# A change to a kernel

A Trainium2 kernel in raw Bass. Each change is traced through the code before it is run; then its result is given, and at the end why.

## The inputs

From the reference program:

~~~python
D_MODEL = 1024
BATCH = 1
SEQ = 512
DEPTH = 1
A_HEADS = 4
A_QK_DIM = 64
A_V_DIM = 128
A_WIDTH = A_HEADS * A_V_DIM
B_WIDTH = 512
B_CONV = 3
C_HEADDIM = 64
C_WIDTH = 512
C_HEADS = C_WIDTH // C_HEADDIM
C_GROUPS = 2
C_HPG = C_HEADS // C_GROUPS
C_STATE = 128
C_CONV = 4
C_CONV_CH = C_WIDTH + 2 * C_GROUPS * C_STATE
DT_MIN = 1e-3
DT_MAX = 1e-1
D_HEADS = 4
D_HEAD_DIM = 128
D_WIDTH = D_HEADS * D_HEAD_DIM
Q_BLOCK = 128
N_BRANCH = 4
BRANCH_WIDTH = 512
CHUNK = 64
D_FF = 2816
FFN_CONV = 3
EPS = 1e-6
NEG = -1e30
SPLITS = (A_HEADS * A_QK_DIM, A_HEADS * A_QK_DIM, A_WIDTH, A_WIDTH, A_HEADS, A_HEADS,
          B_WIDTH, B_WIDTH, B_WIDTH,
          C_WIDTH, C_CONV_CH, C_HEADS,
          D_WIDTH, D_WIDTH, D_WIDTH,
          N_BRANCH * D_MODEL)
P_IN = sum(SPLITS)
SPLIT_POINTS = tuple(int(v) for v in np.cumsum(SPLITS)[:-1])
kernel_name = 'hybrid_gated_mlstm_shortconv_ssd_stickbreak'
_drawn_inputs = setup_inputs
def setup_inputs(seed: int = 0) -> dict:
    key = jax.random.key(seed)
    ks = jax.random.split(key, 22)
    f32 = jnp.float32
    def nrm(k, shape, scale):
        return jax.random.normal(k, shape, f32) * scale
    def gain(k, shape):
        return 1.0 + 0.1 * jax.random.normal(k, shape, f32)
    dt0 = jnp.exp(jax.random.uniform(ks[9], (DEPTH, C_HEADS), f32, math.log(DT_MIN), math.log(DT_MAX)))
    return {
        'x': nrm(ks[0], (BATCH, SEQ, D_MODEL), 1.0),
        'mix_norm_g': gain(ks[1], (DEPTH, D_MODEL)),
        'w_in': nrm(ks[2], (DEPTH, D_MODEL, P_IN), D_MODEL ** -0.5),
        'a_igate_b': nrm(ks[3], (DEPTH, A_HEADS), 0.1),
        'a_fgate_b': jnp.linspace(3.0, 6.0, A_HEADS, dtype=f32)[None, :] + nrm(ks[4], (DEPTH, A_HEADS), 0.1),
        'a_norm_g': gain(ks[5], (DEPTH, A_WIDTH)),
        'b_conv_w': nrm(ks[6], (DEPTH, B_CONV, B_WIDTH), B_CONV ** -0.5),
        'c_conv_w': nrm(ks[7], (DEPTH, C_CONV, C_CONV_CH), C_CONV ** -0.5),
        'c_conv_b': nrm(ks[8], (DEPTH, C_CONV_CH), 0.02),
        'c_dt_bias': jnp.log(jnp.expm1(dt0)),
        'c_a_log': jnp.log(jax.random.uniform(ks[10], (DEPTH, C_HEADS), f32, 1.0, 16.0)),
        'c_d_skip': gain(ks[11], (DEPTH, C_HEADS)),
        'c_norm_g': gain(ks[12], (DEPTH, C_WIDTH)),
        'w_lift': nrm(ks[13], (DEPTH, N_BRANCH, BRANCH_WIDTH, D_MODEL), BRANCH_WIDTH ** -0.5),
        'w_out': nrm(ks[14], (DEPTH, D_MODEL, D_MODEL), D_MODEL ** -0.5),
        'ffn_norm_g': gain(ks[15], (DEPTH, D_MODEL)),
        'w_up': nrm(ks[16], (DEPTH, D_MODEL, 2 * D_FF), D_MODEL ** -0.5),
        'ffn_conv_w': nrm(ks[17], (DEPTH, FFN_CONV, 2 * D_FF), FFN_CONV ** -0.5),
        'ffn_conv_b': nrm(ks[18], (DEPTH, 2 * D_FF), 0.02),
        'w_down': nrm(ks[19], (DEPTH, D_FF, D_MODEL), D_FF ** -0.5),
        'final_norm_g': gain(ks[20], (D_MODEL,)),
    }
def setup_inputs(seed=0):
    import zlib
    import numpy as np
    out = dict(_drawn_inputs(seed))
    spreads = {}
    factors = {'a_igate_b': 8.0, 'c_conv_b': 5.022, 'ffn_conv_b': 4.88}
    for name, (base, spread) in spreads.items():
        noise = np.random.default_rng([zlib.crc32(name.encode()), seed]).standard_normal(out[name].shape)
        drawn = base * np.exp(spread * noise) if base else spread * noise
        out[name] = jnp.asarray(drawn.astype(out[name].dtype))
    for name, factor in factors.items():
        out[name] = (out[name] * factor).astype(out[name].dtype)
    return out
~~~

## The kernel

This version passes the check below. Parts that the changes do not touch are left out, as marked.

~~~python
from contextlib import ExitStack
import numpy as np
import concourse.bass as bass
from concourse import mybir
ALU = mybir.AluOpType
ACT = mybir.ActivationFunctionType
F32 = mybir.dt.float32
F32R = mybir.dt.float32r
P = 128
T = 512
D = 1024
KD = D // P
FF = 2816
NFF = FF // P
NB = T // P
BLK_W = [T - P * j for j in range(NB)]
BLK_O = [sum(BLK_W[:j]) for j in range(NB)]
PACK = sum(BLK_W)
EPS = 1e-6
NEG = -1e30
LINE = 512
NCOL = 4
SLICE = [(0, 256), (256, 512), (512, 1024)]
SLICE_OF = [0, 0, 1, 1, 2, 2, 2, 2]
A_HEADS, C_HEADS, D_HEADS = 4, 8, 4
A_SCALE = 64 ** -0.5
D_SCALE = 128 ** -0.5
U_DQ, U_DK, U_DV = 0, 4, 8
U_SMALL = 12
U_AQ, U_AK, U_AV, U_AO = 13, 15, 17, 21
U_XBC, U_GL_D, U_Z, U_B = 25, 33, 45, 49
U_GL_A, U_GL_B, U_GL_C = 61, 73, 85
U_OUT = 97
U_UP = U_OUT + KD
U_DOWN = U_UP + 2 * NFF
RING = 4
HALF = D // 2
N_PLAIN = 6
N_PAIR = (NFF - N_PLAIN) // 2
N_LOAD = U_DOWN + N_PLAIN
PRODUCTS = ("P1", "P5", "P6", "P3", "P7", "P2", "P4")
U_OF = {n: N_LOAD + 4 * q for q, n in enumerate(PRODUCTS)}
GL = {U_GL_D: 0, U_GL_A: 1, U_GL_B: 0, U_GL_C: 1}
D_AT = [12 + 4 * h for h in range(D_HEADS)]
A_AT = [33 + 4 * h for h in range(A_HEADS)]
A_PAIR = [A_AT[0], A_AT[2] - 1]
C_T = 52
C_AT = [C_T + 2 + 5 * (h // 2) + 2 * (h % 2) for h in range(C_HEADS)]
C_Y = [C_AT[2 * p + 1] + 2 for p in range(4)]
C_SQ = C_Y[3] + 2
V_MIX, V_FFN, V_FIN, V_AG = 0, 8, 16, 24
V_BCW, V_CCW, V_CCB, V_CNG, V_DSK = 28, 40, 72, 80, 84
V_FCW = 88
N_VEC = V_FCW + 4 * 2 * NFF
def front_tiles():
    made = {}
    for u in range(U_OUT):
        n, who = 1, "dve"
        if u in (U_DV, U_DV + 1, U_DV + 2, U_AV, U_AV + 2):
            n = 0
        elif u == U_DV + 3:
            n = 4
        elif u in (U_AV + 1, U_AV + 3):
            n = 2
        elif U_AO <= u < U_AO + 4 or U_Z <= u < U_Z + 4:
            who = "act"
        for g in GL:
# ... lines 68 to 71 left out
def build(nc, w_stream, w_quad, xT, vecs, rowsm, finrow, out_tok):
# ... lines 73 to 81 left out
    PEEL = 4
# ... lines 83 to 89 left out
    UPS = 2 * NFF - PEEL
    def gb(o):
        return (GB + X[1:] + X[:1])[bank_of[o]]
    ctx = ExitStack()
    base = 16512
    def at(name, shape, dt, offset):
        return nc.alloc_sbuf_tensor_at(name, shape, dt, offset=offset)
    class Map:
        def __init__(self, offset):
            self.at = offset
        def put(self, name, shape, dt=F32):
            size = 4 * int(np.prod(shape[1:]))
            t = at(name, shape, dt, self.at)
            self.at += (size + 31) // 32 * 32
            return t
    m = Map(base)
    raw = m.put("raw", [P, RING, 1024])
    w_hi = m.put("w_hi", [P, RING, 1024], F32R)
    w_lo = m.put("w_lo", [P, RING, 1024], F32R)
# ... lines 109 to 185 left out
    TURNED = g.at
    def quarter(name, dt=F32):
        return g.put(name, [P, N_PAIR, 2 * P], dt)
    A11_AT = g.at
    a11_hi, a11_lo = quarter("a11_hi", F32R), quarter("a11_lo", F32R)
    a12_hi, a12_lo = quarter("a12_hi", F32R), quarter("a12_lo", F32R)
    A22_AT = g.at
    a22, a5, s2, s4 = (quarter(n) for n in ("a22", "a5", "s2", "s4"))
    assert g.at <= Y1 - 3 * 4 * T
    g.at = Y1 - 3 * 4 * T
    f_sq = g.put("f_sq", [P, T])
    f_ac = g.put("f_ac", [P, T])
    f_rs = g.put("f_rs", [P, T])
    XN_LO = base + 3 * RING * 4096 + KD * 4 * T
    S3_AT = XN_LO + 4 * 4 * T
    s3 = at("s3", [P, N_PAIR, 2 * P], F32, S3_AT)
    QB = N_PAIR * 2 * P * 4
    def low(name, offset):
        return at(name, [P, N_PAIR, 2 * P], F32R, offset)
    h5, h2, h4, h3, h22 = (low(n, o) for n, o in (("h5", XN_LO), ("h2", F0 + 5 * 4 * T), ("h4", A11_AT),
                                                  ("h3", A11_AT + QB), ("h22", XN_LO)))
    l22, l5, l2, l4 = (low(n, A22_AT + q * QB) for q, n in enumerate(("l22", "l5", "l2", "l4")))
    l3 = low("l3", S3_AT)
    wr = at("wr", [P, RING, 1024], F32, Y1)
    wr2 = at("wr2", [P, RING, 1024], F32, F0 + 5 * 4 * T + QB)
    assert F0 + 5 * 4 * T + QB + 16384 <= A11_AT
    SPLIT = [(a5, h5, l5), (s2, h2, l2), (s4, h4, l4), (s3, h3, l3), (a22, h22, l22)]
    x1 = at("x1", [P, KD, T], F32, C0 + 5 * 4 * T)
    assert TURNED + KD * 4 * T <= C0 + 5 * 4 * T
    x2 = at("x2", [P, NB, D], F32, base + 3 * RING * 4096)
    fin_bc = at("fin_bc", [P, D], F32, F0 + 2 * 4 * T)
    x1_turned = at("x1_turned", [P, KD, T], F32, TURNED)
    xg, st = f_cv[:, 0, :, :], f_ac
    GB = [ctx.enter_context(nc.psum_tensor(f"gb{i}", [P, T], F32)) for i in range(4)]
    X = [ctx.enter_context(nc.psum_tensor(f"xb{i}", [P, T], F32)) for i in range(4)]
    DOWN_PS = X + [GB[(TILES0 + BANK0 + q) % 4] for q in range(4)]
    Q11, Q12, Q21, Q22 = range(4)
    PLAIN_ORDER = (0, 1, 4, 5, 2, 3, 6, 7)
    T_ADDS = [(Q12, "P5"), (Q22, "P6"), (Q12, "P7"), (Q21, "P4")]
    STAGE = [(t, j) for t in range(3) for j in range(RING)]
    for j in range(RING):
        STAGE += [(3, j), ("P2", j)]
    STAGE_AT = {item: N_LOAD + g for g, item in enumerate(STAGE)}
    B_PS, A_PS, C_PS = DOWN_PS[0:2], DOWN_PS[2:4], DOWN_PS[4:6]
    OPERAND = {"P1": (a11_hi, a11_lo, B_PS), "P5": (h5, l5, C_PS), "P6": (h2, l2, B_PS), "P3": (h4, l4, C_PS),
               "P7": (h3, l3, B_PS), "P2": (a12_hi, a12_lo, A_PS), "P4": (h22, l22, B_PS)}
    scr = nc.dram_tensor("scr_rows", [8, T], F32).ap()
    scr_x = nc.dram_tensor("scr_x", [T, D], F32).ap()
    scr_a = nc.dram_tensor("scr_a", [8, PACK], F32).ap()
    names = """raw0 raw1 raw2 raw3 x0 x1 x2 x3 x4 x5 x6 x7 head0_0 head1_0 head0_1 head1_1 head0_2 head1_2 head_hi head_lo vec_loaded vec_rest rsm_loaded built filled masks masks_r
        hi_ready lo_ready unit_done psum_read_dve psum_read_act act_own dve_own
        wr_in0 wr_in1 wr_in2 wr_in3 wr2_in0 wr2_in1 wr2_in2 wr2_in3
        xg_hi xg_ready n1_sqr n1_acc n1_sum n1_rstd n1_xn n1_hi xn_ready
        merged_put merged_hi merged_ready
        dv_done d_scores d_masked d_soft_in d_soft d_sp_hi d_sp_lo d_suffix d_expo d_weights d_out d_hi d_lo
        g_sel g_sum g_split g_log g_rows g_en g_trans g_cols rows_out a_out
        a_nm a_en a_arg a_dec a_scores a_shared a_kept a_w a_wsum a_whi a_wlo a_sqhi a_sqlo a_numden a_h a_sq a_sum a_rstd a_y a_hi a_lo
        b_hi b_lo x_tap z_made
        c_trans c_xdt c_cb c_cbm c_abc c_arg c_dec c_w c_y c_z c_sq c_acc c_sum c_rstd c_fin c_hi c_lo
        x_again x1_turned x1_out x1_back fin_loaded wo_hi wo_xg_ready wo_sq wo_acc n2_sum n2_rstd
        f_tap f_tap1 f_conv f_silu f_h f_hi f_lo f_a5 f_s2 f_a22 s_hi s_lo t_added s_read o_part o_half o_add0 o_add1 o_sq o_gain o_rstd o_fin0 o_fin1
        out_stored""".split()
    S = {n: ctx.enter_context(nc.semaphore(n)) for n in names}
    block = ctx.enter_context(nc.Block())
    def fh(h):
        return slice(h * HALF, h * HALF + HALF)
    def gain(v, k):
        return vec[:, v + k:v + k + 1]
    def mg(k):
        return (y_hi0[:, k, :], y_lo0[:, k, :]) if k < 4 else (xn_hi[:, k, :], xn_lo[:, k, :])
    def x1g(k):
        return (xn_hi[:, k, :], xn_lo[:, k, :]) if k < 4 else (y_hi1[:, k - 4, :], y_lo1[:, k - 4, :])
    def merged_at(s):
        return {U_GL_C + 4: (0, 1), U_GL_C + 7: (2, 3), U_OUT - 1: (4, 5), U_OUT: (6, 7)}.get(s, ())
    def blk(j):
        return slice(BLK_O[j], BLK_O[j] + BLK_W[j])
    def odd_scores(j):
        return (GB[3][:, :], X[3][:, 0:3 * P], X[2][:, 2 * P:T], X[3][:, 3 * P:T])[j]
    def even_scores(j):
        return (X[0][:, :], X[1][:, 0:3 * P], X[2][:, 0:2 * P], X[1][:, 3 * P:T])[j]
    def odd_kept(j):
        return sc_0[:, 0:T] if j == 0 else sc_0[:, T:T + BLK_W[1]] if j == 1 else \
            sc_1[:, BLK_O[j] - BLK_O[2]:BLK_O[j] - BLK_O[2] + BLK_W[j]]
    def diag(j):
        return slice(BLK_O[j], BLK_O[j] + P)
    @block.sync
    def _(sp):
        def head(u, n):
            c = slice(*SLICE[n])
            sp.dma_start(raw[:, u, c], w_stream[u][:, c]).then_inc(S[f"head{u}_{n}"], 16)
        head(0, 0)
        for k in range(KD):
            sp.dma_start(x_in[:, k, :], xT[:, k, :]).then_inc(S[f"x{k}"], 16)
            if k == 0:
                head(1, 0)
            elif k in (2, 3):
                head(0, k - 1)
                head(1, k - 1)
        for r in (2, 3):
            sp.dma_start(raw[:, r, :], w_stream[r]).then_inc(S[f"raw{r}"], 16)
        sp.dma_start(vec[:, V_BCW:], vecs[:, V_BCW:]).then_inc(S["vec_rest"], 16)
        with sp.Fori(1, N_LOAD // RING) as i:
            for r in range(RING):
                sp.wait_ge(S["lo_ready"], RING * i - RING + r + 1)
                sp.dma_start(raw[:, r, :], w_stream[RING * i + r]).then_inc(S[f"raw{r}"], 16)
        for u in range(N_LOAD // RING * RING, N_LOAD):
            sp.wait_ge(S["lo_ready"], u - RING + 1)
            sp.dma_start(raw[:, u % RING, :], w_stream[u]).then_inc(S[f"raw{u % RING}"], 16)
        sp.wait_ge(S["unit_done"], U_DOWN)
        for j in range(RING):
            sp.dma_start(wr[:, j, :], w_quad[Q11, j]).then_inc(S[f"wr_in{j}"], 16)
        def stage(item):
            at_ = STAGE_AT[item]
            if at_ < N_LOAD + RING:
                sp.wait_ge(S["lo_ready"], at_ - RING + 1)
            else:
                t, j = STAGE[at_ - RING - N_LOAD]
                if t == "P2":
                    sp.wait_ge(S["lo_ready"], U_OF["P2"] + j + 1)
                else:
                    sp.wait_ge(S["t_added"], RING * t + j + 1)
            q = Q21 if item[0] == "P2" else T_ADDS[item[0]][0]
            sp.dma_start(raw[:, at_ % RING, :], w_quad[q, item[1]]).then_inc(S[f"raw{at_ % RING}"], 16)
        for item in STAGE[0:RING]:
            stage(item)
        sp.wait_ge(S["unit_done"], U_DOWN + N_PLAIN)
        for j in range(RING):
            sp.dma_start(wr2[:, j, :], w_quad[Q22, j]).then_inc(S[f"wr2_in{j}"], 16)
        for item in STAGE[RING:]:
            stage(item)
        for tt in range(NB):
            sp.wait_ge(S["o_fin0"], tt + 1)
            sp.dma_start(out_tok[:, tt, fh(0)], x2[:, tt, fh(0)]).then_inc(S["out_stored"], 16)
            if tt < NB - 1:
                sp.wait_ge(S["o_fin1"], tt + 1)
                sp.dma_start(out_tok[:, tt, fh(1)], x2[:, tt, fh(1)]).then_inc(S["out_stored"], 16)
        sp.wait_ge(S["out_stored"], 16 * 2 * NB)
    @block.gpsimd
    def _(pool):
        pool.memset(ones[:], 1.0).then_inc(S["built"], 1)
        pool.memset(cst[:, 0:1], 1.0).then_inc(S["built"], 1)
        pool.memset(cst[:, 1:2], EPS).then_inc(S["built"], 1)
        pool.dma_start(rsm[:], rowsm).then_inc(S["rsm_loaded"], 16)
        pool.wait_ge(S["n1_rstd"], 1)
        for k in range(KD):
            pool.tensor_tensor(x_in[:, k, :], x_in[:, k, :], stg[:, 1, :], ALU.mult).then_inc(S["n1_xn"], 1)
        pool.memset(ident[:], 0.0).then_inc(S["filled"], 1)
        pool.memset(tri[:], 1.0).then_inc(S["filled"], 1)
        pool.memset(causal[:], 1.0).then_inc(S["filled"], 1)
        pool.wait_ge(S["filled"], 3)
        pool.affine_select(out=ident[:], in_=ident[:], compare_op=ALU.not_equal, fill=1.0, base=0,
                           pattern=[[-1, P]], channel_multiplier=1).then_inc(S["masks"], 1)
        pool.affine_select(out=tri[:], in_=tri[:], compare_op=ALU.is_ge, fill=0.0, base=0,
                           pattern=[[-1, P]], channel_multiplier=1).then_inc(S["masks"], 1)
        pool.affine_select(out=causal[:], in_=causal[:], compare_op=ALU.is_ge, fill=0.0, base=0,
                           pattern=[[1, P]], channel_multiplier=-1).then_inc(S["masks"], 1)
# ... lines 342 to 379 left out
    def _(pe):
        def gemm(out, r, c0, rhs, ks, kk0=0, kstep=1, first=True, last_=True):
            for n, k in enumerate(ks):
                lo, hi = c0 + n * P, c0 + n * P + P
                for q, (w, x) in enumerate(((w_hi, 0), (w_hi, 1), (w_lo, 0))):
                    ins = pe.matmul(out, w[:, r, lo:hi], rhs(k)[x], start=(first and n == 0 and q == 0),
                                    stop=(last_ and n == len(ks) - 1 and q == 2))
            return ins
        def xn(k):
            return xn_hi[:, k, :], xn_lo[:, k, :]
        def xg(k):
            return y_hi[k // 4][:, k % 4, :], y_lo[k // 4][:, k % 4, :]
        def bank_free(o):
            before = [p for p in range(o) if bank_of[p] == bank_of[o]]
            if before:
                who, n = order[before[-1]]
                pe.wait_ge(S[f"psum_read_{who}"], n)
        def unit(u):
            o = first_tile[u]
            n = made[u][0]
            pe.wait_ge(S["lo_ready"], u + 1)
            if U_DV <= u < U_DV + 4:
                part = u - U_DV
# ... lines 403 to 431 left out
            if gl and (u - gl[0]) % 3 == 2:
                s = GL[gl[0]]
                def yk(k):
                    return y_hi[s][:, k, :], y_lo[s][:, k, :]
                for q in range(2):
                    ins = gemm(gb(o + q)[:, :], u % RING, q * T, yk, range(4))
            elif u == U_SMALL:
                for n in range(KD // NCOL):
                    for c in range(NCOL):
# ... lines 441 to 451 left out
        def head(u, k, w, x, first, last_):
            return pe.matmul(GB[u][:, :], w[:, u, k * P:k * P + P], xg(k)[x], start=first, stop=last_)
        for k in range(KD):
# ... lines 455 to 459 left out
            for u in (0, 1):
                pe.wait_ge(*((S["lo_ready"], u + 1) if n == 2 else (S["head_lo"], 2 * n + u + 1)))
                head(u, k, w_lo, 0, False, False)
            pe.wait_ge(S["xg_ready"], k + 1)
# ... lines 464 to 466 left out
        for u in range(U_OUT):
# ... lines 468 to 477 left out
            if u == 3:
                pe.wait_ge(S["lo_ready"], u + 1)
                gemm(GB[u][:, :], u, 0, xg, range(4), last_=False)
                pe.wait_ge(S["n1_acc"], 1)
# ... lines 482 to 519 left out
            if u - 3 in D_AT:
# ... lines 521 to 524 left out
                for j in range(NB):
                    for jj in range(j, NB):
                        for part in (sp_hi, sp_lo):
                            ins = pe.matmul(X[j][:, P * (jj - j):BLK_W[j]], (tri_r if jj == j else ones_r)[:],
                                            part[:, blk(jj)], start=(jj == j and part is sp_hi),
                                            stop=(jj == NB - 1 and part is sp_lo), skip_group_check=True)
                    ins.then_inc(S["d_suffix"], 1)
            if u in A_PAIR:
# ... lines 533 to 602 left out
        for u in range(U_OUT, U_UP):
            pe.wait_ge(S["lo_ready"], u + 1)
            bank_free(first_tile[u])
            for k in range(KD):
# ... lines 607 to 610 left out
        for u in range(U_UP, U_UP + PEEL):
            pe.wait_ge(S["lo_ready"], u + 1)
            bank_free(first_tile[u])
            for k in range(KD):
# ... lines 615 to 621 left out
        with pe.Fori(0, UPS // 4) as i:
            for q in range(4):
                pe.wait_ge(S["lo_ready"], U_UP + PEEL + 4 * i + q + 1)
                pe.wait_ge(S["psum_read_dve"], DVE0 - 3 + 4 * i + q)
                ins = gemm(GB[(TILES0 + BANK0 + q) % 4][:, :], (U_UP + q) % RING, 0, x1g, range(KD))
                ins.then_inc(S["unit_done"], 1)
        def plain(k, n):
            tt, h = n // 2, n % 2
            for q, (x, w) in enumerate(((p_hi, w_hi), (p_hi, w_lo), (p_lo, w_hi))):
                ins = pe.matmul(DOWN_PS[n][:, :], x[:, k, tt * P:tt * P + P], w[:, (U_DOWN + k) % RING, fh(h)],
                                start=(k == 0 and q == 0), stop=(k == N_PLAIN - 1 and q == 2), skip_group_check=True)
            return ins
        for k in range(N_PLAIN):
            pe.wait_ge(S["lo_ready"], U_DOWN + k + 1)
            pe.wait_ge(S["f_lo"], k + 1)
            for n in PLAIN_ORDER:
# ... lines 638 to 643 left out
        def step(name, j, half, tau, first, last_):
            hi_, lo_, ps = OPERAND[name]
            r, p = (U_OF[name] + j) % RING, 2 * j + half
            for q, (x, w) in enumerate(((hi_, w_hi), (hi_, w_lo), (lo_, w_hi))):
                ins = pe.matmul(ps[tau][:, :], x[:, p, tau * P:tau * P + P], w[:, r, fh(half)],
                                start=(first and q == 0), stop=(last_ and q == 2), skip_group_check=True)
            return ins
        pe.wait_ge(S["f_lo"], NFF)
        for name in PRODUCTS:
            if name == "P1":
                pe.wait_ge(S["o_half"], 2)
            elif name == "P5":
                pe.wait_ge(S["o_half"], 4)
                pe.wait_ge(S["s_lo"], 2)
            elif name == "P6":
                pe.wait_ge(S["s_read"], 2)
                pe.wait_ge(S["s_lo"], 4)
            elif name == "P3":
                pe.wait_ge(S["s_read"], 4)
                pe.wait_ge(S["s_lo"], 6)
            elif name == "P7":
                pe.wait_ge(S["s_read"], 6)
                pe.wait_ge(S["s_lo"], 8)
            elif name == "P2":
                pe.wait_ge(S["o_half"], 6)
            else:
                pe.wait_ge(S["o_add1"], 4)
                pe.wait_ge(S["s_lo"], 10)
            fresh = name in ("P1", "P5", "P2")
            if name != "P4":
                for j in range(RING):
                    pe.wait_ge(S["lo_ready"], U_OF[name] + j + 1)
                    for half in range(2):
                        for tau in range(2):
                            ins = step(name, j, half, tau, fresh and j == 0 and half == 0, j == 3 and half == 1)
                    ins.then_inc(S["unit_done"], 1)
            else:
                for tau in range(2):
                    for j in range(RING):
                        if tau == 0:
                            pe.wait_ge(S["lo_ready"], U_OF[name] + j + 1)
                        for half in range(2):
                            ins = step(name, j, half, tau, False, j == 3 and half == 1)
                    ins.then_inc(S["o_part"], 1)
    @block.scalar
    def _(act):
        own = [0]
        EXP_LN, SIGMOID, SILU = "natural_log_exp_and_others", "sigmoid_and_others", "silu_and_others"
        loaded = [None]
        def table(name):
            if loaded[0] != name:
                act.preload_act_table_set(name)
                loaded[0] = name
        def link(ins):
            own[0] = own[0] + 1
            ins.then_inc(S["act_own"], 1)
            act.wait_ge(S["act_own"], own[0])
        def hi(u, r, rep, n=1024):
            act.wait_ge(S[f"raw{r}"], 16 * rep + (0 if r < 2 else 16))
            act.activation(w_hi[:, r, 0:n], raw[:, r, 0:n], ACT.Copy).then_inc(S["hi_ready"], 1)
        def rstd(out, summed, n):
            table(EXP_LN)
            link(act.activation(out, summed, ACT.Ln, bias=cst[:, 1:2], scale=1.0 / n))
            return act.activation(out, out, ACT.Exp, scale=-0.5)
        act.dma_start(vec[:, 0:V_BCW], vecs[:, 0:V_BCW]).then_inc(S["vec_loaded"], 16)
        table(EXP_LN)
        def head(u, n):
            c = slice(*SLICE[n])
            act.wait_ge(S[f"head{u}_{n}"], 16)
            act.activation(w_hi[:, u, c], raw[:, u, c], ACT.Copy)\
                .then_inc(S["hi_ready" if n == 2 else "head_hi"], 1)
        def square(k):
            act.activation(sq1[:, k, :], x_in[:, k, :], ACT.Square).then_inc(S["n1_sqr"], 1)
        head(0, 0)
        act.wait_ge(S["vec_loaded"], 16)
        for k in range(KD):
# ... lines 720 to 722 left out
            if k == 0:
                head(1, 0)
            elif k in (2, 3):
                head(0, k - 1)
                head(1, k - 1)
# ... lines 728 to 732 left out
        def evac(u):
# ... lines 734 to 737 left out
            if U_AO <= u < U_AO + 4:
                table(SIGMOID)
                act.activation(ao[:, u - U_AO, :], ps[:, :], ACT.Sigmoid).then_inc(S["psum_read_act"], 1)
            elif U_Z <= u < U_Z + 4:
                if u == U_Z:
                    act.wait_ge(S["a_scores"], 2)
                    act.wait_ge(S["a_w"], A_HEADS)
                table(SILU)
                act.activation(zy[:, u - U_Z, :], ps[:, :], ACT.Silu).then_inc(S["psum_read_act"], 1)
            elif U_XBC <= u < U_XBC + 8:
                c = u - U_XBC
                if c == 0:
# ... lines 750 to 762 left out
            for g in GL:
                if g <= u < g + 12 and (u - g) % 3 < 2:
# ... lines 765 to 769 left out
                    if 1 <= n < 5:
                        act.wait_ge(S["psum_read_dve"], order[first_tile[U_GL_D + 3 * (n - 1) + 2] + q][1])
                    elif n >= 5:
                        act.wait_ge(S["merged_put"], 2 * (n - 5) + q + 1)
                    act.activation(gate[:, q, :], ps[:, :], ACT.Sigmoid).then_inc(S["psum_read_act"], 1)
# ... lines 775 to 898 left out
        def turn_out(b):
            act.dma_start(scr_x.rearrange("(t j) (k a i) -> a j k t i", j=32, a=4, i=32)[b],
                          x1_turned[32 * b:32 * b + 32, :, :].rearrange("j k (t i) -> j k t i", i=32))\
                .then_inc(S["x1_out"], 16)
# ... lines 903 to 925 left out
        def hi_loop(u, r, i, n=1024):
            act.wait_ge(S["unit_done"], u + 1)
            hi(0, r, i, n)
        def up(i, q, p=None):
            side, half = q % 2, q // 2
            hi_loop(U_UP + PEEL + 4 * i + q, (U_UP + q) % RING, (U_UP + PEEL + q + RING) // RING + i)
# ... lines 932 to 935 left out
            if side == 1:
                act.wait_ge(S["f_conv"], tile)
                act.activation(f_si[:], f_cv[:, half, 0, :], ACT.Silu).then_inc(S["f_silu"], 1)
                act.wait_ge(S["f_h"], pair + 1)
                if p is None:
                    act.activation(p_hi[:, pair, :], f_cv[:, half, 1, :], ACT.Copy).then_inc(S["f_hi"], 1)
                else:
# ... lines 943 to 946 left out
        SOLO = (N_PLAIN - PEEL // 2) // 2
# ... lines 948 to 954 left out
        for u in range(U_DOWN, N_LOAD - RING):
            act.wait_ge(S["unit_done"], u + 1)
            hi(u + RING, u % RING, (u + RING) // RING)
        act.wait_ge(S["f_lo"], NFF)
        act.wait_ge(S["f_a22"], N_PAIR)
        def split_hi(n):
            x, high, _ = SPLIT[n]
            for e in range(2):
                act.activation(high[:, 4 * e:4 * e + 4, :], x[:, 4 * e:4 * e + 4, :], ACT.Copy).then_inc(S["s_hi"], 1)
        def hi_of(name, j):
            u = U_OF[name] + j
            act.wait_ge(S["unit_done"], u - RING + 1)
            if name == "P2":
                at_ = STAGE_AT["P2", j]
                act.wait_ge(S[f"raw{at_ % RING}"], 16 * (at_ // RING) + (0 if at_ % RING < 2 else 16))
                src = raw[:, at_ % RING, :]
            else:
                src = (wr2 if name in ("P3", "P7") else wr)[:, j, :]
                if name == "P1":
                    act.wait_ge(S[f"wr_in{j}"], 16)
                elif name == "P3":
                    act.wait_ge(S[f"wr2_in{j}"], 16)
                else:
                    act.wait_ge(S["t_added"], RING * [n for _, n in T_ADDS].index(name) + j + 1)
            act.activation(w_hi[:, u % RING, :], src, ACT.Copy).then_inc(S["hi_ready"], 1)
        def square_early(tt):
            act.wait_ge(S["o_add1"], tt + 1)
            act.activation(f_sq[:], x2[:, tt, fh(1)], ACT.Square, accum_out=st[:, 4 * tt:4 * tt + 1])\
                .then_inc(S["o_sq"], 1)
            own_sq[0] += 1
            act.wait_ge(S["o_sq"], own_sq[0])
            link(act.activation(st[:, 4 * tt + 2:4 * tt + 3], st[:, 4 * tt:4 * tt + 1], ACT.Identity,
                                bias=cst[:, 1:2], scale=1.0 / D))
        own_sq = [0]
        split_hi(0)
        for name in PRODUCTS:
            if name == "P5":
                split_hi(1)
            elif name == "P6":
                act.wait_ge(S["unit_done"], U_OF["P1"] + RING)
                split_hi(2)
            elif name == "P3":
                split_hi(3)
            elif name == "P2":
                act.wait_ge(S["unit_done"], U_OF["P5"] + RING)
                split_hi(4)
            for j in range(RING):
                hi_of(name, j)
            if name == "P2":
                square_early(0)
                square_early(1)
        table(EXP_LN)
        square_early(2)
        square_early(3)
        for tt in range(NB):
            act.wait_ge(S["o_add0"], tt + 1)
            act.activation(f_sq[:], x2[:, tt, fh(0)], ACT.Square, accum_out=st[:, 4 * tt + 1:4 * tt + 2])\
                .then_inc(S["o_sq"], 1)
            act.wait_ge(S["o_sq"], NB + tt + 1)
            link(act.activation(st[:, 4 * tt + 3:4 * tt + 4], st[:, 4 * tt + 1:4 * tt + 2], ACT.Ln,
                                bias=st[:, 4 * tt + 2:4 * tt + 3], scale=1.0 / D))
            act.activation(st[:, 4 * tt + 3:4 * tt + 4], st[:, 4 * tt + 3:4 * tt + 4], ACT.Exp, scale=-0.5)\
                .then_inc(S["o_rstd"], 1)
            act.wait_ge(S["o_rstd"], tt + 1)
            act.wait_ge(S["o_gain"], tt + 1)
            act.activation(x2[:, tt, fh(1)], xg[:, tt % 2, :], ACT.Identity, scale=st[:, 4 * tt + 3:4 * tt + 4])\
                .then_inc(S["o_fin1"], 1)
        act.wait_ge(S["o_fin1"], NB)
        act.dma_start(out_tok[:, NB - 1, fh(1)], x2[:, NB - 1, fh(1)]).then_inc(S["out_stored"], 16)
    @block.vector
    def _(dve):
        own = [0]
        def link(ins):
            own[0] = own[0] + 1
            ins.then_inc(S["dve_own"], 1)
            dve.wait_ge(S["dve_own"], own[0])
        def lo(u, r, n=1024):
            dve.wait_ge(S["hi_ready"], u + 1)
            dve.tensor_tensor(w_lo[:, r, 0:n], raw[:, r, 0:n], w_hi[:, r, 0:n].bitcast(F32), ALU.subtract)\
                .then_inc(S["lo_ready"], 1)
        def small_gain(u, r):
            dve.wait_ge(S["hi_ready"], u + 1)
            dve.tensor_tensor(w_small[:], raw[:, r, :].rearrange("p (k c) -> p k c", k=KD)[:, :, 0:P // NCOL],
                              vec[:, V_MIX:V_MIX + KD].unsqueeze(2).to_broadcast([P, KD, P // NCOL]), ALU.mult)\
                .then_inc(S["lo_ready"], 1)
        def split_lo(out, x, high):
            return dve.tensor_tensor(out, x, high.bitcast(F32), ALU.subtract)
        def split_gain(out, x, v, k, high):
            return dve.scalar_tensor_tensor(out=out, in0=x, scalar=gain(v, k), in1=high.bitcast(F32),
                                            op0=ALU.mult, op1=ALU.subtract)
        def head(u, n):
            c = slice(*SLICE[n])
            dve.wait_ge(*((S["hi_ready"], u + 1) if n == 2 else (S["head_hi"], 2 * n + u + 1)))
            dve.tensor_tensor(w_lo[:, u, c], raw[:, u, c], w_hi[:, u, c].bitcast(F32), ALU.subtract)\
                .then_inc(S["lo_ready" if n == 2 else "head_lo"], 1)
        head(0, 0)
        head(1, 0)
# ... lines 1052 to 1068 left out
        def evac(u):
# ... lines 1070 to 1074 left out
            def read(ins):
                ins.then_inc(S["psum_read_dve"], 1)
            if u < U_DK:
                if u == 0:
                    dve.wait_ge(S["n1_rstd"], 1)
                read(dve.scalar_tensor_tensor(out=dq[:, u, :], in0=ps[:, :], scalar=D_SCALE, in1=stg[:, 1, :],
                                              op0=ALU.mult, op1=ALU.mult))
            elif u < U_DV:
                read(dve.tensor_tensor(dk[:, u - U_DK, :], ps[:, :], stg[:, 1, :], ALU.mult))
            elif u < U_DV + 4:
                for tb in range(NB):
                    if tb < NB - 1:
# ... lines 1087 to 1089 left out
                    read(dve.tensor_copy(dv[:, tb, :], GB[tb][:, :]))
            elif U_AV <= u < U_AV + 4:
                c = (u - U_AV) // 2
                for q in range(2):
                    read(dve.tensor_copy(av[:, 2 * q:2 * q + 2, 256 * c:256 * c + 256],
                                         gb(o + q)[:, :].rearrange("p (b c) -> p b c", b=2)))
            elif u == U_SMALL:
                read(dve.tensor_copy(g_in[:], ps[:, :]))
            elif U_AQ <= u < U_AK:
                read(dve.tensor_scalar(aq[:, u - U_AQ, :], ps[:, :], A_SCALE, None, ALU.mult))
            elif U_AK <= u < U_AV:
                read(dve.tensor_copy(ak[:, u - U_AK, :], ps[:, :]))
            elif U_XBC <= u < U_XBC + 8:
                c = u - U_XBC
                if c == 0:
# ... lines 1105 to 1114 left out
                read(ins)
            elif U_B <= u < U_B + 12:
                c, what = (u - U_B) // 3, (u - U_B) % 3
                if what == 0:
                    if c == 0:
                        dve.wait_ge(S["a_numden"], 4)
                    read(dve.tensor_copy(stg[:, 0, :], ps[:, :]))
                elif what == 1:
                    if c == 0:
                        dve.wait_ge(S["a_sum"], 4)
# ... lines 1125 to 1130 left out
                    tap = V_BCW + 3 * c
                    link(dve.tensor_scalar(stg[:, 1, :], stg[:, 0, :], vec[:, tap + 2:tap + 3], None, ALU.mult))
                    for back in (1, 2):
                        link(dve.scalar_tensor_tensor(out=stg[:, 1, back:T], in0=stg[:, 0, 0:T - back],
# ... lines 1135 to 1157 left out
        for u in range(U_OUT):
            if u == U_DV + 3:
                evac(u)
            if u + RING == U_SMALL:
                small_gain(u + RING, u % RING)
            elif u < U_OUT - 1:
                lo(u + RING, u % RING)
            else:
                dve.wait_ge(S["unit_done"], u + 1)
            s = u + 1
            if s - 4 in D_AT:
                h = D_AT.index(s - 4)
                for j in range(NB):
                    dve.wait_ge(S["d_suffix"], NB * h + j + 1)
                    ins = dve.tensor_tensor(t0[:, blk(j)], t0[:, blk(j)], X[j][:, 0:BLK_W[j]], ALU.subtract)
                ins.then_inc(S["d_expo"], 1)
            if u != U_DV + 3:
# ... lines 1175 to 1209 left out
            if s == 14:
# ... lines 1211 to 1213 left out
                ps = GB[3]
                link(dve.tensor_scalar(g_i[:], ps[0:4, :], rsm[0:4, 0:1], None, ALU.add))
                link(dve.tensor_scalar(g_x[0:4, :], ps[32:36, :], rsm[0:4, 1:2], -1.0, ALU.add, ALU.mult))
                dve.tensor_scalar(g_x[32:40, :], ps[64:72, :], rsm[32:40, 1:2], None, ALU.add)\
                    .then_inc(S["g_split"], 1)
            if s == 15:
# ... lines 1220 to 1224 left out
            if s == 17:
                link(dve.tensor_tensor(g_row[0:4, :], g_i[:], g_b[0:4, :], ALU.add))
                link(dve.tensor_tensor_scan(g_i[:], g_row[0:4, :], g_row[0:4, :], 0.0, ALU.max, ALU.max))
                link(dve.tensor_scalar(g_b[32:40, :], g_sp[32:40, :], rsm[32:40, 3:4], -1.0, ALU.mult, ALU.mult))
                link(dve.tensor_scalar(g_nm[:, 0, :], g_i[:], -1.0, None, ALU.mult))
                link(dve.tensor_tensor(g_nm[:, 1, :], g_b[0:4, :], g_i[:], ALU.subtract))
                link(dve.tensor_copy(g_row[32:40, :], g_sp[32:40, :]))
            if s == 19:
# ... lines 1233 to 1333 left out
            if s in C_AT:
# ... lines 1335 to 1339 left out
                for j in range(NB):
                    dve.tensor_scalar(tt[:, blk(j)], abc[:, blk(j)], colT[:, j, 64 + h:65 + h], 0.0,
                                      ALU.subtract, ALU.min).then_inc(S["c_arg"], 1)
            if s - 1 in C_AT:
                h = C_AT.index(s - 1)
# ... lines 1345 to 1396 left out
        for q in range(PEEL):
# ... lines 1398 to 1413 left out
            if side == 1:
# ... lines 1415 to 1418 left out
                split_lo(p_lo[:, half, :], w, p_hi[:, half, :]).then_inc(S["f_lo"], 1)
        def up(i, q, p=None):
            side, half = q % 2, q // 2
            tile, pair = PEEL + 4 * i + q, PEEL // 2 + 2 * i + half
# ... lines 1423 to 1433 left out
            if side == 1:
# ... lines 1435 to 1437 left out
                dve.wait_ge(S["f_hi"], pair + 1)
                if p is None:
                    split_lo(p_lo[:, pair, :], w, p_hi[:, pair, :]).then_inc(S["f_lo"], 1)
                elif half == 0:
                    split_lo(a11_lo[:, p, :], w[:, 0:2 * P], a11_hi[:, p, :]).then_inc(S["f_lo"], 1)
                else:
                    dve.wait_ge(S["f_h"], pair + 1)
                    w0 = f_cv[:, 0, 1, :]
                    dve.tensor_tensor(a5[:, p, :], w[:, 2 * P:T], w0[:, 2 * P:T], ALU.subtract).then_inc(S["f_a5"], 1)
                    dve.tensor_tensor(s3[:, p, :], w0[:, 0:2 * P], w0[:, 2 * P:T], ALU.subtract)
                    dve.wait_ge(S["f_a5"], p + 1)
                    dve.scalar_tensor_tensor(out=s2[:, p, :], in0=a5[:, p, :], scalar=-1.0, in1=w0[:, 0:2 * P],
                                             op0=ALU.mult, op1=ALU.subtract).then_inc(S["f_s2"], 1)
                    split_lo(a12_lo[:, p, :], w[:, 0:2 * P], a12_hi[:, p, :])
                    dve.wait_ge(S["f_s2"], p + 1)
                    dve.scalar_tensor_tensor(out=s4[:, p, :], in0=w[:, 0:2 * P], scalar=-1.0, in1=s2[:, p, :],
                                             op0=ALU.mult, op1=ALU.subtract).then_inc(S["f_lo"], 1)
        SOLO = (N_PLAIN - PEEL // 2) // 2
        with dve.Fori(0, SOLO) as i:
            for q in range(4):
                up(i, q)
        dve.wait_ge(S["x1_out"], 16 * NB)
        with dve.Fori(0, N_PAIR) as p:
            for q in range(4):
                up(p + SOLO, q, p)
        for u in range(U_DOWN, N_LOAD - RING):
            lo(u + RING, u % RING)
        def split_low(n):
            x, high, low_ = SPLIT[n]
            for e in range(2):
                dve.wait_ge(S["s_hi"], 2 * n + e + 1)
                split_lo(low_[:, 4 * e:4 * e + 4, :], x[:, 4 * e:4 * e + 4, :], high[:, 4 * e:4 * e + 4, :])\
                    .then_inc(S["s_lo"], 1)
        def source(name, j):
            if name == "P2":
                return raw[:, STAGE_AT["P2", j] % RING, :]
            return (wr2 if name in ("P3", "P7") else wr)[:, j, :]
        def lo_of(name, j):
            u = U_OF[name] + j
            dve.wait_ge(S["hi_ready"], u + 1)
            dve.tensor_tensor(w_lo[:, u % RING, :], source(name, j), w_hi[:, u % RING, :].bitcast(F32), ALU.subtract)\
                .then_inc(S["lo_ready"], 1)
        def add(t, j):
            at_ = STAGE_AT[t, j]
            dve.wait_ge(S[f"raw{at_ % RING}"], 16 * (at_ // RING) + (0 if at_ % RING < 2 else 16))
            tile = source(T_ADDS[t][1], j)
            dve.wait_ge(S["t_added"], RING * t + j)
            dve.tensor_tensor(tile, tile, raw[:, at_ % RING, :], ALU.add).then_inc(S["t_added"], 1)
        def lows(name, t=None):
            if t is None:
                for j in range(RING):
                    lo_of(name, j)
                return
            add(t, 0)
            for j in range(RING):
                if j < RING - 1:
                    add(t, j + 1)
                lo_of(name, j)
        def take(n, tt, h, sign, sem):
            ps = DOWN_PS[n]
            dve.tensor_tensor(x2[:, tt, fh(h)], x2[:, tt, fh(h)], ps[:, :], sign).then_inc(S[sem], 1)
        def plain_read(m):
            n = PLAIN_ORDER[m]
            if m < 2 * NB - 1:
                dve.wait_ge(S["o_part"], m + 1)
            else:
                dve.wait_ge(S["unit_done"], U_DOWN + N_PLAIN)
            take(n, n // 2, n % 2, ALU.add, "o_half")
        def product_read(name, n0, tiles, h, sign, sem, sums):
            dve.wait_ge(S["unit_done"], U_OF[name] + RING)
            dve.wait_ge(*sums)
            for tau in range(2):
                take(n0 + tau, tiles[tau], h, sign, sem)
        def gained(tt):
            dve.wait_ge(S["o_add1"], tt + 1)
            if tt >= 2:
                dve.wait_ge(S["o_fin1"], tt - 1)
            dve.tensor_tensor(xg[:, tt % 2, :], x2[:, tt, fh(1)], fin_bc[:, fh(1)], ALU.mult).then_inc(S["o_gain"], 1)
        B0, A0_, C0_ = 0, 2, 4
        split_low(0)
        for j in range(RING - 1):
            lo_of("P1", j)
        dve.wait_ge(S["x1_back"], 16)
        for m in range(4):
            plain_read(m)
        lo_of("P1", RING - 1)
        for m in range(4, 2 * NB):
            plain_read(m)
        split_low(1)
        lows("P5", 0)
        product_read("P1", B0, (0, 1), 0, ALU.add, "s_read", (S["o_half"], 2 * NB))
        lows("P6", 1)
        split_low(2)
        product_read("P5", C0_, (2, 3), 1, ALU.subtract, "s_read", (S["s_read"], 2))
        lows("P3")
        split_low(3)
        product_read("P6", B0, (0, 1), 1, ALU.subtract, "s_read", (S["s_read"], 4))
        lows("P7", 2)
        product_read("P3", C0_, (0, 1), 1, ALU.subtract, "o_add1", (S["s_read"], 6))
        dve.wait_ge(S["fin_loaded"], 16)
        gained(0)
        gained(1)
        split_low(4)
        lows("P2", 3)
        product_read("P7", B0, (2, 3), 1, ALU.subtract, "o_add1", (S["o_add1"], 2))
        lows("P4")
        product_read("P2", A0_, (0, 1), 0, ALU.add, "o_add0", (S["o_add1"], 4))
        for tt in range(NB):
            if tt >= 2:
                gained(tt)
                dve.wait_ge(S["o_part"], 2 * NB - 1 + tt - 1)
                take(B0 + tt - 2, tt, 0, ALU.add, "o_add0")
            dve.wait_ge(S["o_rstd"], tt + 1)
            dve.scalar_tensor_tensor(out=x2[:, tt, fh(0)], in0=x2[:, tt, fh(0)], scalar=st[:, 4 * tt + 3:4 * tt + 4],
                                     in1=fin_bc[:, fh(0)], op0=ALU.mult, op1=ALU.mult).then_inc(S["o_fin0"], 1)
    ctx.close()
def lay_out(inputs):
    f = {k: np.asarray(v) for k, v in inputs.items()}
    w_in = f["w_in"][0]
    def slabs(w):
        k, n = w.shape
        return np.ascontiguousarray(w.reshape(k // P, P, n).transpose(1, 0, 2)).reshape(P, -1)
    c = np.cumsum([0, 256, 256, 512, 512, 4, 4, 512, 512, 512, 512, 1024, 8, 512, 512, 512, 4096])
    (aq, ak, av, ao, ai, af, bb, bc, bx, cz, cx, cdt, sq, sk, sv, gt) = [w_in[:, c[n]:c[n + 1]] for n in range(16)]
    stream = np.zeros((N_LOAD, P, 1024), np.float32)
    def put(u, w, width=P):
        for n in range(w.shape[1] // width):
            stream[u + n] = slabs(w[:, n * width:(n + 1) * width])
    def put_tokens(u, w):
        for n in range(2):
            s = slabs(w[:, 256 * n:256 * n + 256])
            stream[u + 2 * n], stream[u + 2 * n + 1] = s[:, :1024], s[:, 1024:]
    put(U_DQ, sq); put(U_DK, sk);
    for n in range(4):
        stream[U_DV + n] = slabs(sv[256 * n:256 * n + 256])
    small = np.zeros((D, P), np.float32)
    small[:, 0:4], small[:, 4:8], small[:, 8:16] = ai, af, cdt
    stream[U_SMALL] = slabs(small)
    put(U_AQ, aq); put(U_AK, ak); put_tokens(U_AV, av); put(U_AO, ao)
    put(U_Z, cz); put(U_XBC, cx)
    for n in range(4):
        for q, w in enumerate((bc, bx, bb)):
            stream[U_B + 3 * n + q] = slabs(w[:, n * P:n * P + P])
# ... lines 1581 to 1600 left out
    def cols(v):
        v = v.reshape(-1, v.shape[-1] // P, P)
        return v.transpose(2, 1, 0)
# ... lines 1604 to 1625 left out
def kernel(**inputs):
    import concourse.bacc as bacc
    from concourse.bass_utils import run_bass_kernel_spmd
    nc = bacc.Bacc("TRN2", target_bir_lowering=False, num_devices=1)
    arrays = lay_out(inputs)
    aps = [nc.dram_tensor(n, a.shape, mybir.dt.from_np(a.dtype), kind="ExternalInput").ap()
           for n, a in arrays.items()]
    out = nc.dram_tensor("out_tok", (P, NB, D), F32, kind="ExternalOutput").ap()
    build(nc, *aps, out)
    r = run_bass_kernel_spmd(nc, [arrays], core_ids=[0])
    got = r.results[0]["out_tok"]
    return np.ascontiguousarray(got.transpose(1, 0, 2)).reshape(1, T, D)
~~~

## The check

Each version is built for the chip and then run in the instruction-level simulator with its race detector on. The run must end, and the outputs must be finite and agree with the reference within bounds. A version can fail by a data race, a semaphore race, a deadlock, NaN or inf, wrong values, a read of memory that it has not written, or a refusal by the build. The simulator fills memory that was never written with NaN and refuses most reads of bytes that still belong to an earlier tile. The race detector takes semaphore waits and drains, with what follows from them, as order. Queue order serves between TensorE's matmuls and transposes, except in the row-tile case below; on another engine it does not order a compute instruction's write after an earlier compute instruction's read, whatever the distance. It also counts as data races, when nothing orders them, two engines on one PSUM bank and 32-partition quadrant, reads included; two matmuls from different row tiles of one tiling mode into one bank and quadrant; and two Pool instructions in which different Q7 cores both read or both write the same 16 partitions, the cores being counted from each operand's start partition. A wait on an engine's compute instruction covers its earlier compute instructions. Most reads of SBUF or PSUM bytes last written under another tensor's name are refused, padding included.

## Change 1, to the kernel above

~~~diff
--- before.py
+++ after.py
@@ -222,9 +222,7 @@
     Q11, Q12, Q21, Q22 = range(4)
     PLAIN_ORDER = (0, 1, 4, 5, 2, 3, 6, 7)
     T_ADDS = [(Q12, "P5"), (Q22, "P6"), (Q12, "P7"), (Q21, "P4")]
-    STAGE = [(t, j) for t in range(3) for j in range(RING)]
-    for j in range(RING):
-        STAGE += [(3, j), ("P2", j)]
+    STAGE = [(t, j) for t in (0, 1, 2, "P2") for j in range(RING)]
     STAGE_AT = {item: N_LOAD + g for g, item in enumerate(STAGE)}
     B_PS, A_PS, C_PS = DOWN_PS[0:2], DOWN_PS[2:4], DOWN_PS[4:6]
     OPERAND = {"P1": (a11_hi, a11_lo, B_PS), "P5": (h5, l5, C_PS), "P6": (h2, l2, B_PS), "P3": (h4, l4, C_PS),
@@ -300,10 +298,7 @@
                 sp.wait_ge(S["lo_ready"], at_ - RING + 1)
             else:
                 t, j = STAGE[at_ - RING - N_LOAD]
-                if t == "P2":
-                    sp.wait_ge(S["lo_ready"], U_OF["P2"] + j + 1)
-                else:
-                    sp.wait_ge(S["t_added"], RING * t + j + 1)
+                sp.wait_ge(S["t_added"], RING * t + j + 1)
             q = Q21 if item[0] == "P2" else T_ADDS[item[0]][0]
             sp.dma_start(raw[:, at_ % RING, :], w_quad[q, item[1]]).then_inc(S[f"raw{at_ % RING}"], 16)
         for item in STAGE[0:RING]:
@@ -988,14 +983,12 @@
         own_sq = [0]
         split_hi(0)
         for name in PRODUCTS:
-            if name == "P5":
+            if name == "P6":
+                act.wait_ge(S["unit_done"], U_OF["P1"] + RING)
                 split_hi(1)
-            elif name == "P6":
-                act.wait_ge(S["unit_done"], U_OF["P1"] + RING)
                 split_hi(2)
             elif name == "P3":
                 split_hi(3)
-            elif name == "P2":
                 act.wait_ge(S["unit_done"], U_OF["P5"] + RING)
                 split_hi(4)
             for j in range(RING):
@@ -1478,21 +1471,14 @@
             dve.tensor_tensor(w_lo[:, u % RING, :], source(name, j), w_hi[:, u % RING, :].bitcast(F32), ALU.subtract)\
                 .then_inc(S["lo_ready"], 1)
         def add(t, j):
-            at_ = STAGE_AT[t, j]
-            dve.wait_ge(S[f"raw{at_ % RING}"], 16 * (at_ // RING) + (0 if at_ % RING < 2 else 16))
+            if t < 3:
+                at_ = STAGE_AT[t, j]
+                dve.wait_ge(S[f"raw{at_ % RING}"], 16 * (at_ // RING) + (0 if at_ % RING < 2 else 16))
+            else:
+                at_ = STAGE_AT["P2", j]
             tile = source(T_ADDS[t][1], j)
             dve.wait_ge(S["t_added"], RING * t + j)
             dve.tensor_tensor(tile, tile, raw[:, at_ % RING, :], ALU.add).then_inc(S["t_added"], 1)
-        def lows(name, t=None):
-            if t is None:
-                for j in range(RING):
-                    lo_of(name, j)
-                return
-            add(t, 0)
-            for j in range(RING):
-                if j < RING - 1:
-                    add(t, j + 1)
-                lo_of(name, j)
         def take(n, tt, h, sign, sem):
             ps = DOWN_PS[n]
             dve.tensor_tensor(x2[:, tt, fh(h)], x2[:, tt, fh(h)], ps[:, :], sign).then_inc(S[sem], 1)
@@ -1517,31 +1503,53 @@
         split_low(0)
         for j in range(RING - 1):
             lo_of("P1", j)
+            add(0, j)
         dve.wait_ge(S["x1_back"], 16)
         for m in range(4):
             plain_read(m)
-        lo_of("P1", RING - 1)
+        lo_of("P1", 3)
+        add(0, 3)
         for m in range(4, 2 * NB):
             plain_read(m)
+        for j in range(RING - 1):
+            lo_of("P5", j)
+            add(1, j)
+        product_read("P1", B0, (0, 1), 0, ALU.add, "s_read", (S["o_half"], 2 * NB))
+        lo_of("P5", 3)
+        add(1, 3)
         split_low(1)
-        lows("P5", 0)
-        product_read("P1", B0, (0, 1), 0, ALU.add, "s_read", (S["o_half"], 2 * NB))
-        lows("P6", 1)
+        for j in range(RING - 1):
+            lo_of("P6", j)
+        product_read("P5", C0_, (2, 3), 1, ALU.subtract, "s_read", (S["s_read"], 2))
+        lo_of("P6", 3)
         split_low(2)
-        product_read("P5", C0_, (2, 3), 1, ALU.subtract, "s_read", (S["s_read"], 2))
-        lows("P3")
+        lo_of("P3", 0)
         split_low(3)
+        lo_of("P3", 1)
+        lo_of("P3", 2)
+        split_low(4)
         product_read("P6", B0, (0, 1), 1, ALU.subtract, "s_read", (S["s_read"], 4))
-        lows("P7", 2)
+        lo_of("P3", 3)
+        for j in range(RING - 1):
+            add(2, j)
+            lo_of("P7", j)
         product_read("P3", C0_, (0, 1), 1, ALU.subtract, "o_add1", (S["s_read"], 6))
+        add(2, 3)
+        lo_of("P7", 3)
+        for j in range(RING - 1):
+            lo_of("P2", j)
+            add(3, j)
+        product_read("P7", B0, (2, 3), 1, ALU.subtract, "o_add1", (S["o_add1"], 2))
+        lo_of("P2", 3)
+        add(3, 3)
+        lo_of("P4", 0)
+        lo_of("P4", 1)
         dve.wait_ge(S["fin_loaded"], 16)
         gained(0)
         gained(1)
-        split_low(4)
-        lows("P2", 3)
-        product_read("P7", B0, (2, 3), 1, ALU.subtract, "o_add1", (S["o_add1"], 2))
-        lows("P4")
+        lo_of("P4", 2)
         product_read("P2", A0_, (0, 1), 0, ALU.add, "o_add0", (S["o_add1"], 4))
+        lo_of("P4", 3)
         for tt in range(NB):
             if tt >= 2:
                 gained(tt)
~~~

### Trace

1. Hunks, in order.
 - `STAGE`: the fourth group becomes `("P2", j)`, and the `(3, j)` loads vanish (`raw` slots, `STAGE_AT`).
 - SP `stage`: every later item waits on `t_added`.
 - ACT: `split_hi(1)` moves from before P5 to before P6, and `split_hi(4)` from before P2 to before P3 (`s_hi`, `h2`, `h22`).
 - DVE `add`: t=3 reads the P2 tile in `raw` with no raw wait. `lows` is removed.
 - DVE tail: adds, lows, splits, reads and gains are interleaved anew (`wr`, `wr2`, `w_lo`, `x2`, `lo_ready`, `t_added`, `s_lo`, `s_read`).

2. Numbers. U_OUT=97, U_UP=105, U_DOWN=105+44=149, N_LOAD=155. U_OF is P1=155, P5=159, P6=163, P3=167, P7=171, P2=175, P4=179. STAGE_AT is (0,j)=155+j, (1,j)=159+j, (2,j)=163+j, ("P2",j)=167+j, so j=0 always uses raw slot 3 and j=1..3 use slots 0..2.

3. Can raw be overwritten too soon? Item 159+j waits `t_added >= j+1`, which add(0,j) raises after reading that slot. Item 163+j waits 4+j+1, and item 167+j waits 8+j+1. Each previous reader of a slot is the add named by the wait. No later load replaces the P2 tiles, so add(3,j) may read them late. Closed by `sp.wait_ge(S["t_added"], RING * t + j + 1)`.

4. Is add(3,j) reading a tile that has landed? It follows `lo_of("P2", j)`, which waits `hi_ready >= 175+j+1`. ACT raised that after waiting for the raw semaphore of `STAGE_AT["P2", j]`: for j=0, 16*(167//4)+16 = 672. The DMA is therefore complete. Both quadrants asked for are Q21, so the data match. Closed.

5. ACT overlays. h2 is written after `unit_done >= U_OF["P1"] + RING`. h4 and h3 lie over a11, whose reader P1 is finished. h22 shares XN_LO with h5, whose reader is P5. ACT now waits `U_OF["P5"] + RING` = 163 before `split_hi(4)`, so h5 is free. l22 is written in place over a22 after `s_hi` 9 and 10. Closed.

6. Deadlock? Start to P5: lo_of(P1,0..2) need hi_ready, and ACT's hi_of(P1,j) waits unit_done 152+j, which comes from plain steps alone. P1 on PE needs o_half 2. DVE reaches P5 after all plain reads. P5 on PE needs s_lo 2, supplied by split_low(0), so delaying split 1 does not stop it. P6 needs s_lo 4 and s_read 2: split_low(1) waits for ACT's split_hi(1), whose wait is unit_done 159, reached once P1 is complete.

7. Deadlock, middle. ACT now waits for all of P5 before hi_of(P3,0). P5's last low, lo_of(P5,3), precedes split_low(1), so that wait ends. lo_of(P3,0) needs P6 step 0, which needs s_lo 4: present. product_read P6 comes before lo_of(P3,3) and needs the lows of P6, all issued. P3 gets s_read 4 and s_lo 6. P7 gets s_read 6 and s_lo 8.

8. Deadlock, end. product_read P7 waits unit_done 175 after lo_of(P7,3). For hi_of(P4,0), ACT first runs square_early(0) and (1), needing o_add1 2 from the P3 read, already issued. lo_of(P4,3) waits for P2's step 3, whose low is done. P4 needs o_add1 4 and s_lo 10, both supplied. No cycle is found.

9. `wr` in place, first trip. lo_of("P1", 0) is `dve.tensor_tensor(w_lo[...], source(name, j), ...)`, and its source is `wr[:, 0, :]`. The very next DVE instruction is add(0,0): `dve.tensor_tensor(tile, tile, raw[...], ALU.add)` with tile = source("P5", 0) = `wr[:, 0, :]`. It writes the 4096 bytes per partition that the previous instruction reads. What orders the write after that read?
 - The raw3 wait is for 16*38+16 = 624. SP issued that DMA after `lo_ready >= 152`, while lo_of(P1,0) raises lo_ready to 156. The chain stops short of it.
 - The `t_added` wait is for 0, which is trivial.
 - hi_ready 156 orders only ACT's read.
 No wait on lo_ready 156 or anything after it stands between the two. DVE queue order is not taken by the check as ordering a write after a read.

10. Second trip: add(0,1) waits `t_added >= 1`, i.e. add(0,0), which is issued before lo_of(P1,1). It covers lo_of(P1,0) but not lo_of(P1,1), whose source is the tile being written. raw0 needs 16*39 = 624 and its DMA waits lo_ready 153. The same gap exists for j=2 and j=3. In P5, add(1,0) waits t_added 4 (add(0,3)), which is older than lo_of(P5,0); raw at 159 waits t_added 1. The read of `wr[:, 0, :]` is again uncovered.

11. The removed `lows` issued add(t,j+1) before lo_of(name,j), so each add's own wait reached the lows of the previous product for j>0. The j=0 add stood far from the earlier low, with PE waits between. By required counts alone those waits do not name the earlier low either, for instance lo_of(P3,0) before add(2,0). That leaves some doubt about how strictly such a pair is counted. In the new order no compute instruction stands between `lo_of("P1", 0)` and `add(0, 0)`. The Trainium skill's Vector engine page says the DRAIN is a start-to-start gap and not a data-visibility fence; that passage measures read-after-write, so the write-after-read verdict rests on the check's own rule.

12. Remaining adds. add(2,j) writes `wr2[:, j, :]` after lo_of(P3,j). t_added 8 is older than those lows, so add(2,0) is not closed by a named count, while add(2,1) onward waits on add(2,0), which follows every P3 low. add(3,j) writes `wr` last read by lo_of(P6,j): it waits on add(2,3), issued later than those lows. Closed. PSUM reads keep the `unit_done` waits, and the PE waits on `s_read`, `o_half` and `o_add1` still guard reuse.

13. Weighing. No deadlock, stale raw tile or wrong quadrant appears, and values would match if the reads finish first. The first fault met is the in-place add on `wr[:, 0, :]` directly behind lo_of("P1", 0), present on every schedule. The forecast is a data race report, with some doubt over how same-tile neighbours on the Vector engine are counted.

Verdict before the run: it fails with a data race (chance of passing: 25 in 100).

### Result

The version passed the check. It also gave the right result on a Trainium2 chip.

## Why change 1 passed

A near version read memory that it had not written, or went out of bounds:

~~~text
RuntimeError: Attempt to read data for sbuf tensor p_hi_109 (id: 66) accessed memory that's potentially conflicting with
  - h2_124 (line 96, 
~~~

From that version to this one:

~~~diff
--- before.py
+++ after.py
@@ -983,8 +983,8 @@
         own_sq = [0]
         split_hi(0)
-        split_hi(1)
         for name in PRODUCTS:
             if name == "P6":
                 act.wait_ge(S["unit_done"], U_OF["P1"] + RING)
+                split_hi(1)
                 split_hi(2)
             elif name == "P3":
@@ -1502,5 +1502,4 @@
         B0, A0_, C0_ = 0, 2, 4
         split_low(0)
-        split_low(1)
         for j in range(RING - 1):
             lo_of("P1", j)
@@ -1519,34 +1518,32 @@
         lo_of("P5", 3)
         add(1, 3)
-        split_low(2)
+        split_low(1)
         for j in range(RING - 1):
             lo_of("P6", j)
         product_read("P5", C0_, (2, 3), 1, ALU.subtract, "s_read", (S["s_read"], 2))
         lo_of("P6", 3)
+        split_low(2)
+        lo_of("P3", 0)
         split_low(3)
+        lo_of("P3", 1)
+        lo_of("P3", 2)
         split_low(4)
-        for j in range(RING - 1):
-            lo_of("P3", j)
-            add(2, j)
         product_read("P6", B0, (0, 1), 1, ALU.subtract, "s_read", (S["s_read"], 4))
         lo_of("P3", 3)
+        for j in range(RING - 1):
+            add(2, j)
+            lo_of("P7", j)
+        product_read("P3", C0_, (0, 1), 1, ALU.subtract, "o_add1", (S["s_read"], 6))
         add(2, 3)
-        lo_of("P7", 0)
-        lo_of("P7", 1)
-        lo_of("P7", 2)
-        product_read("P3", C0_, (0, 1), 1, ALU.subtract, "o_add1", (S["s_read"], 6))
         lo_of("P7", 3)
-        lo_of("P2", 0)
-        add(3, 0)
-        lo_of("P2", 1)
-        add(3, 1)
-        lo_of("P2", 2)
-        add(3, 2)
+        for j in range(RING - 1):
+            lo_of("P2", j)
+            add(3, j)
         product_read("P7", B0, (2, 3), 1, ALU.subtract, "o_add1", (S["o_add1"], 2))
         lo_of("P2", 3)
         add(3, 3)
-        dve.wait_ge(S["fin_loaded"], 16)
         lo_of("P4", 0)
         lo_of("P4", 1)
+        dve.wait_ge(S["fin_loaded"], 16)
         gained(0)
         gained(1)
~~~

The easiest place to break is the reuse of bytes by `h2`. `split_hi(1)` writes it on ScalarE, while the plain down products on TensorE read `p_hi` (`for q, (x, w) in enumerate(((p_hi, w_hi), ...`). The near version ran `split_hi(1)` straight after `split_hi(0)`, behind `f_lo` and `f_a22`, which say the operands exist, not that TensorE has read them, and behind the earlier `unit_done` wait for 151, which covers only the first two of the six plain steps. Its message names both tensors: a read of `p_hi_109` meets bytes now under `h2_124`. The message does not name the reading instruction. VectorE's printed reads of `p_hi`, in `split_lo`, are covered by the `f_lo` wait, so the printed reader that is left is a plain matmul.

Here `act.wait_ge(S["unit_done"], U_OF["P1"] + RING)` stands before `split_hi(1)`. That is 159. The plain steps end at U_DOWN + N_PLAIN = 155, so all reads of `p_hi` are over. The original was safe through `hi_of("P1", 3)`, which waits for 158 - 4 + 1 = 155 before `split_hi(1)`. The deciding rule, from the check and the message, is that bytes taken over by another tensor must have no reader left.

`add(0, 0)` directly behind `lo_of("P1", 0)` was accepted. Why the detector accepts it is not pinned by any message. The Trainium skill calls VectorE's queue strict FIFO, and the chip run gave right values.

The trace in hindsight. Steps 9 and 10 took "No wait on lo_ready 156" as enough to forecast a race. The pair was never tested against the original: there `add(0, 0)` also writes `wr[:, 0, :]` after `lo_of("P1", 0)`, with only raw 624, `t_added` 0, `x1_back` (whose DMA is in lines left out), and `hi_ready`, `s_hi`, `o_part` and `unit_done` waits that reach no later than unit 155. That version passes. Step 11 half saw this ("those waits do not name the earlier low either") and gave adjacency a weight the check's rule denies: it says "whatever the distance". Step 13's "present on every schedule" therefore had no support. The passing version has this pair too, so it is no fault under this check.

Step 5 quoted the right wait for `h2` but tested no earlier owner of those bytes, and `p_hi` is never mentioned. The address of `p_hi` is left out, but `wr2`, placed right behind `h2`, is loaded only after `sp.wait_ge(S["unit_done"], U_DOWN + N_PLAIN)`, which hints at it. The deadlock counts in steps 6 to 8 and the 672 in step 4 recount correctly.

To carry over. When a split into reused SBUF bytes is moved earlier, find the last reader of the old tensor and count the wait that covers it. Before calling a same-engine write after read a race, look for the same uncovered pair in the version that passes.
